# A change to a kernel

A Trainium2 kernel in Tile. Each change is traced through the code before it is run; then its result is given, and at the end why.

## The inputs

From the reference program:

~~~python
D_MODEL = 1024
BATCH = 1
SEQ = 256
DEPTH = 1
ATT_Q_HEADS = 8
ATT_KV_HEADS = 2
ATT_HEAD_DIM = 64
WINDOW = 128
ATT_BLOCK = 128
GLA_HEADS = 4
GLA_DK = 64
GLA_DV = 128
GLA_GATE_RANK = 16
GLA_GATE_NORMALIZER = 16.0
GLA_CHUNK = 64
N_EXPERTS = 32
TOP_K = 4
D_EXPERT = 1024
SWIGLU_LIMIT = 7.0
SWIGLU_ALPHA = 1.702
MOE_BLOCK = 128
NORM_EPS = 1e-6
ATT_WIDTH = ATT_Q_HEADS * ATT_HEAD_DIM
ATT_KV_WIDTH = ATT_KV_HEADS * ATT_HEAD_DIM
GLA_K_WIDTH = GLA_HEADS * GLA_DK
GLA_V_WIDTH = GLA_HEADS * GLA_DV
MIX_WIDTH = ATT_WIDTH + GLA_V_WIDTH
IN_SPLITS = (ATT_WIDTH, ATT_KV_WIDTH, ATT_KV_WIDTH, GLA_K_WIDTH, GLA_K_WIDTH, GLA_V_WIDTH, GLA_V_WIDTH, GLA_GATE_RANK)
IN_WIDTH = 2 * ATT_WIDTH + 2 * ATT_KV_WIDTH + 2 * GLA_K_WIDTH + 2 * GLA_V_WIDTH + GLA_GATE_RANK - ATT_WIDTH
D_FF = 2816
A_HEADS = 8
A_HEAD_DIM = 64
A_WIDTH = A_HEADS * A_HEAD_DIM
MOBA_BLOCK = 256
MOBA_TOPK = 3
Q_CHUNK = 64
G_GROUPS = 8
G_CHUNK = 128
G_WIDTH = 512
G_GROUP_DIM = G_WIDTH // G_GROUPS
def setup_inputs(seed=0):
    out = dict(first_inputs(seed))
    for name, value in second_inputs(seed + 1).items():
        if name != "x":
            out[name + "_2"] = value
    return out
def setup_inputs(seed=0):
    import zlib
    import numpy as np
    out = dict(_drawn_inputs(seed))
    spreads = {}
    factors = {'g_post_mix': 4.626,
     'g_post_ffn': 8.0,
     'g_gla_norm': 2.715,
     'sinks': 4.359,
     'b_router': 3.606,
     'b_mlp1': 7.807,
     'b_mlp2': 8.0,
     'ffn1_norm_2': 2.792,
     'mix_norm_2': 2.812,
     'gmlp_ln_g_2': 8.0,
     'gmlp_ln_b_2': 45.82,
     'gmlp_b_s_2': 3.798,
     'b_gate_2': 8.0,
     'ffn2_norm_2': 3.149}
    for name, (base, spread) in spreads.items():
        noise = np.random.default_rng([zlib.crc32(name.encode()), seed]).standard_normal(out[name].shape)
        drawn = base * np.exp(spread * noise) if base else spread * noise
        out[name] = __import__('jax').numpy.asarray(drawn.astype(out[name].dtype))
    for name, factor in factors.items():
        out[name] = (out[name] * factor).astype(out[name].dtype)
    return out
~~~

## The kernel

This version passes the check below. Parts that the changes do not touch are left out, as marked.

~~~python
from contextlib import ExitStack
import numpy as np
import concourse.bass as bass
import concourse.tile as tile
from concourse import mybir
from concourse.bass import ds
from concourse._compat import with_exitstack
F32 = mybir.dt.float32
F32R = mybir.dt.float32r
BF16 = mybir.dt.bfloat16
I32 = mybir.dt.int32
U32 = mybir.dt.uint32
AF = mybir.ActivationFunctionType
OP = mybir.AluOpType
AX = mybir.AxisListType
ET = mybir.EngineType
T = 256
D = 1024
KD = D // 128
NE = 32
CAP = 64
FF = 2816
NF = FF // 128
EPS = 1e-6
NEG = -3.0e38
GB = 2
NA = 4
NB = 2
NC = 4
ND = 2
IN2 = (6, 7, 8, 9, 0, 1, 2, 3, 4, 5)
@with_exitstack
def body(ctx: ExitStack, tc: tile.TileContext, I, out, dbg=None, n_experts=NE):
    nc = tc.nc
    dbg = dbg or {}
    def dump(name, ap):
        if name in dbg:
            nc.gpsimd.dma_start(dbg[name], ap)
    const = ctx.enter_context(tc.tile_pool(name="const", bufs=1))
    xpool = ctx.enter_context(tc.tile_pool(name="xres", bufs=2))
    ring = ctx.enter_context(tc.tile_pool(name="ring", bufs=1))
    rst = ctx.enter_context(ExitStack())
    mconst = rst.enter_context(tc.tile_pool(name="mconst", bufs=1))
    b13 = mconst.tile([128, 2 * D], BF16, name="b13")
    oh3 = mconst.tile([128, NE], BF16, name="oh3")
    b2 = mconst.tile([32, D], F32, name="b2")
    psA = ctx.enter_context(tc.tile_pool(name="psA", bufs=4, space=bass.MemoryType.PSUM))
    psW = ctx.enter_context(tc.tile_pool(name="psW", bufs=4, space=bass.MemoryType.PSUM))
    ctx.enter_context(tc.manual_schedule())
    def acc(name):
        return psA.tile([128, 512], F32, name=name, tag="acc")
    def wps(name):
        return psW.tile([128, 512], F32, name=name, tag="w")
    chunks = []
    state = {"loaded": 0}
    slots = [(ring, "chunk", NA, 10 ** 9)] * NA
    slot_of = {}
    tiles = {}
    where = {}
    def add(key, *parts):
        where[key] = len(chunks)
        chunks.append(parts)
    def load_more():
        while state["loaded"] < len(chunks) and slots:
            i = state["loaded"]
            s = slots.pop(0)
            if i >= s[3]:
                continue
            t = s[0].tile([128, 2048], F32, name="chunk", tag=s[1], bufs=s[2])
            tiles[i] = t
            slot_of[i] = s
            for view, src in chunks[i]:
                nc.sync.dma_start(view(t), src)
            state["loaded"] += 1
    def raw(key):
        return tiles[where[key]]
    def done(key):
        slots.append(slot_of[where[key]])
        load_more()
    def more_slots(stack, name, n, limit, side="left"):
        pool = stack.enter_context(tc.tile_pool(name=name, bufs=1, side=side))
        slots.extend([(pool, name, n, limit)] * n)
        load_more()
    def flat(n):
        return lambda t: t[:, :n]
    def cols(nk, n):
        return lambda t: t[:, :nk * n].rearrange("p (k n) -> p k n", n=n)
    def by_k(w, c0, n):
        return w[:, c0:c0 + n].rearrange("(k p) n -> p k n", p=128)
# ... lines 90 to 95 left out
    for key in seq:
# ... lines 97 to 110 left out
    def add_ffn(n):
        g, u, d = (I[f"ffn{n}_w_{s}_2"][0] for s in ("gate", "up", "down"))
        for p in range(NF // 2):
            add(("g", n, p), (cols(KD, 256), by_k(g, p * 256, 256)))
            add(("u", n, p), (cols(KD, 256), by_k(u, p * 256, 256)))
            add(("d", n, p), (cols(2, 1024), d[p * 256:(p + 1) * 256, :].rearrange("(f p) d -> p f d", p=128)))
# ... lines 117 to 128 left out
    x_tok = xpool.tile([128, 2, D], F32, name="x_tok", tag="x")
    nc.sync.dma_start(x_tok, I["x"][0].rearrange("(a p) d -> p a d", p=128))
    vecs = const.tile([128, 128], F32, name="vecs")
# ... lines 132 to 137 left out
        src = I[name] if len(I[name].shape) == 1 else I[name][0]
        nc.scalar.dma_start(vecs[r:r + n, :], src.rearrange("(c p) -> c p", p=128))
        r += n
    cvec = const.tile([32, 128], F32, name="cvec")
# ... lines 142 to 144 left out
    def bcast(name, n, src):
        t = const.tile([128, n], F32, name=name)
        nc.scalar.dma_start(t, bass.AP(tensor=src.tensor, offset=src.offset, ap=[[0, 128], [1, n]]))
        return t
# ... lines 149 to 151 left out
    w_ga = const.tile([128, KD, 16], F32, name="w_ga")
    nc.scalar.dma_start(w_ga, w_in[:, 2304:2320].rearrange("(k p) n -> p k n", p=128))
    w_up = const.tile([32, 256], F32, name="w_up")
# ... lines 155 to 157 left out
    w_rt = const.tile([128, KD, NE], F32, name="w_rt")
    nc.scalar.dma_start(w_rt, I["w_router"][0].rearrange("(k p) n -> p k n", p=128))
    ident = const.tile([128, 128], F32, name="ident")
    ones = const.tile([128, 128], F32, name="ones")
    avg = const.tile([128, 128], F32, name="avg")
    upper = const.tile([128, 128], F32, name="upper")
    strict = const.tile([128, 128], F32, name="strict")
    ublk = const.tile([128, 128], F32, name="ublk")
# ... lines 166 to 168 left out
    nc.gpsimd.affine_select(ident, ones, pat, OP.is_equal, 0.0, base=0, channel_multiplier=-1)
    nc.gpsimd.affine_select(upper, ones, pat, OP.is_ge, 0.0, base=0, channel_multiplier=-1)
    nc.gpsimd.affine_select(strict, ones, pat, OP.is_gt, 0.0, base=0, channel_multiplier=-1)
    nc.vector.tensor_copy(ublk, upper)
    nc.vector.memset(ublk[0:64, 64:128], 0.0)
    over32 = const.tile([128, 1], F32, name="over32")
    nc.vector.memset(over32, 1.0 / 32.0)
    fold = const.tile([128, NE], F32, name="fold")
    for q in range(4):
        nc.vector.tensor_copy(fold[32 * q:32 * q + 32, :], ident[0:32, 0:32])
    ublk_i = const.tile([128, 128], I32, name="ublk_i")
    nc.vector.tensor_copy(ublk_i, ublk)
    zero = const.tile([128, 128], F32, name="zero")
    nc.vector.memset(zero, 0.0)
    mask1 = const.tile([128, 384], F32, name="mask1")
    mask2 = const.tile([128, 384], F32, name="mask2")
# ... lines 185 to 192 left out
    def iota(name, n, base, mult=0):
        t = const.tile([128, n], F32, name=name)
        nc.gpsimd.iota(t, pattern=[[1, n]], base=base, channel_multiplier=mult,
                       allow_small_or_imprecise_dtypes=True)
        return t
# ... lines 198 to 200 left out
    tokid = const.tile([128, 2], F32, name="tokid")
    nc.gpsimd.iota(tokid, pattern=[[128, 2]], base=0, channel_multiplier=1, allow_small_or_imprecise_dtypes=True)
    def transpose(dst, src):
        nc.tensor.transpose(dst, src, ident)
    def split(pool, src, shape, name, tag, bufs, hi_view=None):
        hi = pool.tile(shape, F32R, name=name + "h", tag=tag + "h", bufs=bufs)
        lo = pool.tile(shape, F32R, name=name + "l", tag=tag + "l", bufs=bufs)
        nc.scalar.activation(hi, src, AF.Copy)
        nc.vector.tensor_tensor(lo, src, hi.bitcast(F32), op=OP.subtract)
        return hi, lo
    def mm3(ps, wl, xl, nk, first=True, k0=0):
        (wh, wo), (xh, xo) = wl, xl
        for k in range(nk):
            for a, b in ((wh(k), xh[:, k0 + k, :]), (wh(k), xo[:, k0 + k, :]), (wo(k), xh[:, k0 + k, :])):
                nc.tensor.matmul(ps, a, b, start=first, stop=False, skip_group_check=True)
                first = False
    def rsqrt(pool, v, n, name):
        h = pool.tile([128, n], I32, name=name + "h", tag=name + "h", bufs=1)
        y = pool.tile([128, n], F32, name=name, tag=name, bufs=2)
        a = pool.tile([128, n], F32, name=name + "a", tag=name + "a", bufs=1)
        nc.vector.tensor_scalar(h, v.bitcast(I32), 1, None, op0=OP.arith_shift_right)
        nc.vector.tensor_scalar(y.bitcast(I32), h, -1.0, 1597463007.0, op0=OP.mult, op1=OP.add)
        for _ in range(3):
            nc.vector.tensor_tensor(a, y, y, op=OP.mult)
            nc.vector.scalar_tensor_tensor(a, a, -0.5, v, op0=OP.mult, op1=OP.mult)
            nc.vector.scalar_tensor_tensor(y, a, 1.5, y, op0=OP.add, op1=OP.mult)
        return y
    class Rstd:
        def __init__(self, pool, ps):
            self.pool, self.ps = pool, ps
            self.p = None
        def add(self, c, square):
            if self.p is None:
                self.p = self.ps("st")
            g = c % 4
            nc.tensor.matmul(self.p[32 * g:32 * g + 32, :T], avg[:, 0:32], square, start=(c < 4), stop=(c >= 4),
                             tile_position=(0, 32 * g), skip_group_check=True)
        def tokens(self):
            pool = self.pool
            part = pool.tile([128, T], F32, name="part", tag="part", bufs=1)
            nc.vector.tensor_copy(part, self.p[:, :T])
            q = self.ps("st2")
            for b in range(2):
                nc.tensor.matmul(q[:, b:b + 1], part[:, b * 128:(b + 1) * 128], over32[:, 0:1], start=(b == 0),
                                 stop=(b == 1), skip_group_check=True)
            v = pool.tile([128, 2], F32, name="var", tag="var", bufs=1)
            nc.vector.tensor_scalar(v, q[:, 0:2], EPS, None, op0=OP.add)
            self.y = rsqrt(pool, v, 2, "rsq")
            return self.y
        def rows(self):
            u = self.ps("st3")
            for b in range(2):
                nc.tensor.matmul(u[:, b * 128:(b + 1) * 128], self.y[:, b:b + 1].to_broadcast([128, 128]), ident,
                                 start=(b == 0), stop=(b == 1), skip_group_check=True)
            return u[:, :T]
    def gain_split(pool, x, gain):
        hi = pool.tile([128, KD, T], F32R, name="nhi", tag="nhi", bufs=1)
        lo = pool.tile([128, KD, T], F32R, name="nlo", tag="nlo", bufs=1)
        for c in range(KD):
            nc.scalar.activation(hi[:, c, :], x[:, c, :], AF.Copy, scale=gain(c))
            nc.vector.scalar_tensor_tensor(lo[:, c, :], x[:, c, :], gain(c), hi[:, c, :].bitcast(F32),
                                           op0=OP.mult, op1=OP.subtract)
        return hi, lo
    def rstd_of(pool, x):
        sq = pool.tile([128, KD, T], F32, name="sq", tag="sq", bufs=1)
        st = Rstd(pool, acc)
        for c in range(KD):
            if c % 2 == 0:
                nc.scalar.activation(sq[:, c:c + 2, :], x[:, c:c + 2, :], AF.Square)
            st.add(c, sq[:, c, :])
        st.tokens()
        rs = pool.tile([128, T], F32, name="rs", tag="rs", bufs=2)
        nc.vector.tensor_copy(rs, st.rows())
        return rs
    def down3(banks, w, xh, xl, first):
        wh, wl = w
        for c in range(KD):
            o = banks[c // 2][:, (c % 2) * 256:(c % 2) * 256 + 256]
            cs = slice(c * 128, (c + 1) * 128)
            f = first and c % 2 == 0
            for a, b in ((wh[:, cs], xh), (wh[:, cs], xl), (wl[:, cs], xh)):
                nc.tensor.matmul(o, a, b, start=f, stop=False, skip_group_check=True)
                f = False
    def rows2(units, key):
        units.plan(key, lambda t: t[:, 0:1024], False)
        units.plan(key, lambda t: t[:, 1024:2048], True)
    class Attention:
        def __init__(self, pool, qT, kT, v_tok, v_col, mask, sink, hi, lo):
            self.pool, self.qT, self.kT, self.v, self.v_col = pool, qT, kT, v_tok, v_col
            self.mask, self.sink, self.hi, self.lo = mask, sink, hi, lo
            self.S, self.PT = {}, {}
        def scores(self, i):
# ... lines 293 to 300 left out
            S = self.S[i] = pool.tile([128, 2, 384], F32, name="S", tag="S", bufs=2)
            st = pool.tile([128, 5, 2, 2], F32, name="attst", tag="attst", bufs=2)
# ... lines 303 to 324 left out
        def values(self, i):
            S = self.S.pop(i)
            PT = self.pool.tile([128, 2, 3, 128], F32, name="PT", tag="PT", bufs=1)
# ... lines 328 to 345 left out
    class Units:
        def __init__(self, pool, bufs, ahead):
            self.pool, self.bufs, self.ahead = pool, bufs, ahead
            self.items, self.got, self.next = [], {}, 0
        def plan(self, key, view, last, spec=None):
            self.items.append((key, view, last, spec))
        def emit_to(self, n):
            while self.next < min(n, len(self.items)):
                key, view, last, spec = self.items[self.next]
                src = view(raw(key))
                hi = self.pool.tile([128, 1024], F32R, name="uh", tag="uh", bufs=self.bufs)
                lo = self.pool.tile([128, 1024], F32R, name="ul", tag="ul", bufs=self.bufs)
# ... lines 358 to 364 left out
        def get(self, i):
            self.emit_to(i + 1 + self.ahead)
            return self.got.pop(i)
    def wview(n):
        return lambda w: (lambda k: w[:, k * n:(k + 1) * n])
    def pair(u, n=128, off=0):
        h, l = u
        return (lambda k: h[:, k * n + off:k * n + off + 128], lambda k: l[:, k * n + off:k * n + off + 128])
    modT = const.tile([128, 48], F32, name="modT")
    vT = const.tile([128, 128], F32, name="vT")
    gs = const.tile([128, 4, 8], F32, name="gs")
    lbias = const.tile([128, NE], F32, name="lbias")
    xT = xpool.tile([128, KD, T], F32, name="xT", tag="x")
    def whole(j):
        return lambda t: t.rearrange("p (k n) -> p k n", n=256)[:, :, j * 128:(j + 1) * 128]
    def twice(j):
        return lambda t: t.rearrange("p (k n) -> p k n", n=256)[:, :, j * 64:(j + 1) * 64][:, :, None, :] \
            .to_broadcast([128, KD, 2, 64])
    def k128(t):
        return t.rearrange("p (k n) -> p k n", n=128)
    def k264(t):
        return t.rearrange("p (k s n) -> p k s n", s=2, n=64)
    with ExitStack() as ph:
        P = ph.enter_context(tc.tile_pool(name="pre", bufs=1, side="right"))
        mixh = P.tile([128, 8, T], F32R, name="mixh")
        mixl = P.tile([128, 8, T], F32R, name="mixl")
# ... lines 391 to 393 left out
        Y = S0.enter_context(tc.tile_pool(name="h1", bufs=1, side="right"))
        h1h = Y.tile([128, KD, T], F32R, name="h1h")
        h1l = Y.tile([128, KD, T], F32R, name="h1l")
        E = S2.enter_context(tc.tile_pool(name="early", bufs=1, side="right"))
        more_slots(S2, "ring0", 4, KD, side="right")
        sq = E.tile([128, KD, T], F32, name="sq")
# ... lines 400 to 403 left out
        cT = P.tile([128, 8], F32, name="cT")
        nc.vector.tensor_copy(cT, p[:, 128:136])
        ce = P.tile([128, 8], F32, name="ce")
        nc.scalar.activation(ce, cT, AF.Sigmoid)
        cpad = P.tile([128, KD, 32], F32, name="cpad")
# ... lines 409 to 418 left out
        modp = {}
        def modulate(i, ks):
            if 0 in ks:
                modp[i] = acc("modp")
            p = modp[i]
            for k in ks:
                w = raw(("ada", i, k))
                for g in range(4):
                    nc.tensor.matmul(p[32 * g:32 * g + 32, :], cpad[:, k, :], w[:, g * 512:(g + 1) * 512],
                                     start=(k == 0), stop=(k == KD - 1), tile_position=(0, 32 * g))
                done(("ada", i, k))
        def modulated(i):
            ms = P.tile([128, 512], F32, name="ms", tag="ms", bufs=1)
            nc.vector.tensor_copy(ms, modp.pop(i))
            pt = acc("modt")
            for b in range(4):
                transpose(pt[:, b * 128:(b + 1) * 128], ms[:, b * 128:(b + 1) * 128])
            r0 = row["b_ada"] + 16 * i
            nc.vector.tensor_tensor(modT[:, 16 * i:16 * i + 16].rearrange("p (g b) -> p b g", g=4),
                                    pt.rearrange("p (b g r) -> p b g r", b=4, g=4)[:, :, :, 0],
                                    vT[:, r0:r0 + 16].rearrange("p (g b) -> p b g", g=4), op=OP.add)
# ... lines 440 to 456 left out
        for c in range(KD + 1):
            if c < KD:
                t = ts[c] = E.tile([128, T], F32, name="nt", tag="nt", bufs=3)
# ... lines 460 to 464 left out
        Z = S0.enter_context(tc.tile_pool(name="att", bufs=1, side="right"))
        Y = S1.enter_context(tc.tile_pool(name="proj", bufs=1, side="right"))
        U = Units(Y, 3, 2)
# ... lines 468 to 476 left out
        qT = P.tile([128, 4, T], F32, name="qT", tag="qT")
        kT = P.tile([128, 2, T], F32, name="kT", tag="kT")
        gqT = P.tile([128, 2, T], F32, name="gqT", tag="gqT")
        gkT = P.tile([128, 2, T], F32, name="gkT", tag="gkT")
        av = P.tile([128, 2, 128], F32, name="av", tag="av")
        gv = P.tile([128, 2, 512], F32, name="gv", tag="gv")
        sgT = P.tile([128, 4, T], F32, name="sgT", tag="sgT")
        A = Attention(Z, qT, lambda i: kT[:, i // 2, :], av, lambda h: 64 * (h // 4), mask1, sink_b,
                      mixh[:, 0:4, :], mixl[:, 0:4, :])
        def to_tok(src, dst):
            pt = wps("tt")
            for b in range(2):
                transpose(pt[:, b * 128:(b + 1) * 128], src[:, b * 128:(b + 1) * 128])
            nc.vector.tensor_copy(dst, pt[:, :256].rearrange("p (b c) -> p b c", b=2))
        def logit_shift():
            p = wps("lb")
            for k in range(KD):
                nc.tensor.matmul(p[:, 0:NE], modT[:, 24 + k:25 + k].to_broadcast([128, 128]), w_rt[:, k, :],
                                 start=(k == 0), stop=(k == KD - 1))
            nc.vector.tensor_tensor(lbias, p[:, 0:NE], rout_b, op=OP.add)
        def first_biases():
            for n in range(0, 2 * D, 512):
                ns = slice(n, n + 512)
                b1 = Y.tile([32, 512], F32, name="b1", tag="b1", bufs=2)
# ... lines 501 to 503 left out
                for q in (1, 2):
                    bp = Y.tile([32, 512], BF16, name="bp", tag="bp", bufs=2)
# ... lines 506 to 514 left out
        bT = Z.tile([128, 8, 64], F32, name="bT")
        gl = Z.tile([128, 512], F32, name="gl")
        qs, ks, kd, qe = (Z.tile([128, 2, T], F32, name=n) for n in ("qs", "ks", "kd", "qe"))
        dec = Z.tile([128, 8], F32, name="dec")
        AT = Z.tile([128, 4, 2, 128], F32, name="AT")
        nc.gpsimd.memset(AT, 0.0)
        kdt = Z.tile([128, 2, 2, 128], F32, name="kdt")
        sts = Z.tile([128, 3, 2, 256], F32, name="sts")
        nc.gpsimd.memset(sts, 0.0)
        o_sb = Z.tile([128, 2, 4, 128], F32, name="o_sb")
        ss = Z.tile([128, 8], F32, name="ss")
        wgh, wgl = split(Y, w_ga, [128, KD, 16], "wga", "wga", 1)
        def gla_gate():
            pg = wps("gap")
            mm3(pg[0:16, :T], (lambda k: wgh[:, k, :], lambda k: wgl[:, k, :]), (h1h, h1l), KD)
            gaT = P.tile([32, T], F32, name="gaT")
# ... lines 531 to 536 left out
            ge = Z.tile([128, 512], F32, name="ge", tag="gexp", bufs=2)
# ... lines 538 to 542 left out
        def gla_sums():
            pb = wps("bp")
            for j in range(2):
                for b in range(2):
                    nc.tensor.matmul(pb[:, j * 256 + b * 128:j * 256 + (b + 1) * 128],
                                     gl[:, b * 256 + j * 128:b * 256 + (j + 1) * 128], ublk,
                                     start=(j == 0 and b == 0), stop=False, skip_group_check=True)
            nc.vector.tensor_copy(bT, pb.rearrange("p (n t) -> p n t", t=64))
            dump("bT", bT)
            nc.scalar.activation(dec, bT[:, :, 63], AF.Exp)
        def gla_scale():
            def g64(t):
                return t.rearrange("p j (n t) -> p (j n) t", t=64)
            mid = bT[:, :, 31:32].to_broadcast([128, 8, 64])
            last = bT[:, :, 63:64].to_broadcast([128, 8, 64])
            for dst, src, a, b in ((qs, gqT, bT, mid), (ks, gkT, mid, bT), (kd, gkT, last, bT), (qe, gqT, bT, None)):
                t = Z.tile([128, 8, 64], F32, name="gexp", tag="gexp", bufs=2)
# ... lines 560 to 598 left out
        def gla_out(b):
# ... lines 600 to 611 left out
            scr = Z.tile([128, 4, 128], F32, name="scr", tag="gexp", bufs=2)
            nc.scalar.activation(scr, po.rearrange("p (h v) -> p h v", h=4), AF.Square, scale=128.0 ** -0.5)
            nc.vector.tensor_reduce(ss[:, b * 4:b * 4 + 4], scr, axis=AX.X, op=OP.add)
        def gla_norm():
            nc.vector.tensor_scalar(ss, ss, EPS, None, op0=OP.add)
            r = rsqrt(Z, ss, 8, "gr")
            for b in range(2):
                for h in range(4):
                    nc.vector.scalar_tensor_tensor(o_sb[:, b, h, :], o_sb[:, b, h, :], r[:, b * 4 + h:b * 4 + h + 1],
                                                   glan_b, op0=OP.mult, op1=OP.mult)
        def gla_end(h):
            pt = wps("ot")
            for b in range(2):
                transpose(pt[:, b * 128:(b + 1) * 128], o_sb[:, b, h, :])
            of = Z.tile([128, T], F32, name="of", tag="of", bufs=2)
            nc.vector.scalar_tensor_tensor(of, pt[:, :T], 0.5, sgT[:, h, :], op0=OP.mult, op1=OP.mult)
            nc.scalar.activation(mixh[:, 4 + h, :], of, AF.Copy)
            nc.vector.tensor_tensor(mixl[:, 4 + h, :], of, mixh[:, 4 + h, :].bitcast(F32), op=OP.subtract)
        def pieces(*f):
            def run():
                for g in f:
                    g()
            return run
        def m(i, *ks):
            return lambda: modulate(i, ks)
        after = {
# ... lines 638 to 651 left out
        for u in range(19):
# ... lines 653 to 658 left out
            elif u == 6 or 11 <= u < 15:
                tmp = Y.tile([128, T], F32, name="vtmp", tag="vtmp", bufs=2)
# ... lines 661 to 676 left out
        Y = S3.enter_context(tc.tile_pool(name="wout", bufs=1, side="right"))
# ... lines 678 to 682 left out
        U = Units(Y, 2, 1)
# ... lines 684 to 694 left out
    with ExitStack() as ph:
        P = ph.enter_context(tc.tile_pool(name="moe", bufs=1, side="right"))
        RS = ph.enter_context(ExitStack())
        R = RS.enter_context(tc.tile_pool(name="route", bufs=1, side="right"))
        more_slots(rst, "ringc", NC, state["moe_end"])
        hth = P.tile([128, 2, D], F32R, name="hth")
        htl = P.tile([128, 2, D], F32R, name="htl")
        q1 = P.tile([128, 2, NE], F32, name="q1")
        gt2 = P.tile([128, 2, NE, 2], F32, name="gt2")
        nit = P.tile([128, NE], I32, name="nit")
        def select(qsl, n, tag="sel", bufs=2):
            sel = P.tile([128, 2, n, CAP], F32R, name="sel", tag=tag, bufs=bufs)
            for b in range(2):
                nc.vector.tensor_tensor(sel[:, b, 0:n, :], slot1[:, None, :].to_broadcast([128, n, CAP]),
                                        qsl(b).to_broadcast([128, n, CAP]), op=OP.is_equal)
            return sel
        def gather(sel, n, tag="xg", bufs=2):
            xg = P.tile([128, KD, n * CAP], F32, name="xg", tag=tag, bufs=bufs)
            w = n * CAP
            for c in range(0, KD, 2):
                p = wps("xgp")
                f = True
                for a in range(2):
                    for b in range(2):
                        for h in (hth, htl):
                            nc.tensor.matmul(p[:, a * w:(a + 1) * w], h[:, b, (c + a) * 128:(c + a + 1) * 128],
                                             sel[:, b, 0:n, :], start=f, stop=False, skip_group_check=True)
                            f = False
                for a in range(2):
                    nc.scalar.activation(xg[:, c + a, 0:w], p[:, a * w:(a + 1) * w], AF.Identity,
                                         bias=modT[:, 24 + c + a:25 + c + a])
            return xg
        def group_select(gi):
            e0 = gi * GB
            n = min(GB, n_experts - e0)
            return select(lambda b: q1[:, b, e0:e0 + n][:, :, None], n)
        def group(gi):
            sel = group_select(gi)
            return sel, gather(sel, min(GB, n_experts - gi * GB))
        ysq = R.tile([128, KD, T], F32, name="ysq")
        yg = R.tile([128, KD, T], F32, name="yg")
# ... lines 736 to 745 left out
        x1 = xpool.tile([128, KD, T], F32, name="x1", tag="x")
# ... lines 747 to 760 left out
        lpart = R.tile([128, T], F32, name="lpart")
# ... lines 762 to 767 left out
        rt = R.tile([128, 2, NE], F32, name="rt")
# ... lines 769 to 778 left out
        v8 = R.tile([128, 2, 8], F32, name="v8")
        i8 = R.tile([128, 2, 8], U32, name="i8")
        if8 = R.tile([128, 2, 8], F32, name="if8")
# ... lines 782 to 786 left out
        oh = R.tile([128, 2, 4, NE], F32, name="oh")
        M = R.tile([128, 2, NE], F32, name="M")
# ... lines 789 to 799 left out
        ex = R.tile([128, 2, 4], F32, name="ex")
        es = R.tile([128, 2, 2], F32, name="esum")
# ... lines 802 to 811 left out
        cur = sel0, gather(sel0, min(GB, n_experts))
        og = R.tile([128, 2, 4, NE], F32, name="og")
# ... lines 814 to 820 left out
        ni = R.tile([128, 2, NE], F32, name="ni")
# ... lines 822 to 826 left out
        gd = R.tile([128, 2, NE], F32, name="gd")
        gT = P.tile([32, T], F32, name="gT")
# ... lines 829 to 836 left out
        o_ps = [acc("moe_o") for _ in range(4)]
        def o_view(c):
            return o_ps[c // 2][:, (c % 2) * 256:(c % 2) * 256 + 256]
        def slots_of(e, sel, j, tg, sg):
            pm = wps("pm")
            for b in range(2):
                for c in range(2):
                    nc.tensor.matmul(pm[64 * c:64 * c + 64, 0:2], sel[:, b, j, :].bitcast(F32), gt2[:, b, e, :],
                                     start=(b == 0), stop=(b == 1), skip_group_check=True)
            nc.vector.tensor_copy(tg, pm[:, 0:2])
            if sg is not None:
                nc.vector.tensor_scalar(sg, iota_t, pm[:, 0:1], None, op0=OP.is_equal)
        def up_start(e):
            us = [wps("u0"), wps("u1")]
            for r in range(2):
                for c in range(2):
                    nc.tensor.matmul(us[r][64 * c:64 * c + 64, :], oh3[:, e:e + 1].to_broadcast([128, CAP]),
                                     b13[:, (2 * r + c) * 512:(2 * r + c + 1) * 512], start=True, stop=False,
                                     skip_group_check=True)
            return us
        def up_k(us, e, k, xg, j):
            w = raw(("m1", e, k))
            for r in range(2):
                for c in range(2):
                    nc.tensor.matmul(us[r][64 * c:64 * c + 64, :], xg[:, k, j * CAP:(j + 1) * CAP],
                                     w[:, (2 * r + c) * 512:(2 * r + c + 1) * 512], start=False,
                                     stop=(k == KD - 1), skip_group_check=True)
        def up(e, *xs):
            us = [up_start(e) for _ in xs]
            for k in range(KD):
                for u, (xg, j) in zip(us, xs):
                    up_k(u, e, k, xg, j)
            return us
        def glu(us):
            a_sb = P.tile([128, 2, 256], F32, name="a_sb", tag="a_sb", bufs=2)
            for r in range(2):
                uv = us[r].rearrange("p (f s) -> p f s", s=2)
                g = P.tile([128, 256], F32, name="g", tag="g", bufs=2)
                s = P.tile([128, 256], F32, name="s", tag="s", bufs=2)
                l = P.tile([128, 256], F32, name="l", tag="l", bufs=2)
                nc.vector.tensor_scalar(g, uv[:, :, 0], 7.0, None, op0=OP.min)
                nc.scalar.activation(s, g, AF.Sigmoid, scale=1.702)
                nc.vector.tensor_scalar(l, uv[:, :, 1], -7.0, 7.0, op0=OP.max, op1=OP.min)
                nc.vector.tensor_tensor(g, g, s, op=OP.mult)
                nc.vector.scalar_tensor_tensor(a_sb[:, r, :], l, 1.0, g, op0=OP.add, op1=OP.mult)
            return a_sb
        def turn(a_sb, aT):
            pt = wps("apt")
            for r in range(2):
                for h in range(2):
                    transpose(pt[:, (2 * r + h) * 128:(2 * r + h + 1) * 128], a_sb[:, r, h * 128:(h + 1) * 128])
                nc.scalar.activation(aT[:, r * 256:(r + 1) * 256], pt[:, r * 256:(r + 1) * 256], AF.Copy)
        def down(e, *xs):
            yps = [wps("yp") for _ in xs]
            for fb in range(8):
                w = raw(("m2", e, fb // 2))
                r, c, h = fb // 4, (fb // 2) % 2, fb % 2
                for yp, (aT, _, _) in zip(yps, xs):
                    for dh in range(2):
                        nc.tensor.matmul(yp[64 * dh:64 * dh + 64, :],
                                         aT[:, (2 * r + h) * 128 + c * 64:(2 * r + h) * 128 + (c + 1) * 64],
                                         w[:, (fb % 2) * 1024 + dh * 512:(fb % 2) * 1024 + (dh + 1) * 512],
                                         start=(fb == 0), stop=(fb == 7), skip_group_check=True)
            for yp, (_, tg, sg) in zip(yps, xs):
                yh = P.tile([128, 512], F32R, name="yh", tag="yh", bufs=1)
                yl = P.tile([128, 512], F32R, name="yl", tag="yl", bufs=1)
                nc.scalar.activation(yh, yp, AF.Copy, scale=tg[:, 1:2])
                nc.vector.scalar_tensor_tensor(yl, yp, tg[:, 1:2], yh.bitcast(F32), op0=OP.mult, op1=OP.subtract)
                for dd in range(4):
                    for dh in range(2):
                        p = slice(64 * dh, 64 * dh + 64)
                        for y in (yh, yl):
                            nc.tensor.matmul(o_view(dh * 4 + dd), y[p, dd * 128:(dd + 1) * 128], sg[p, :],
                                             start=False, stop=False, skip_group_check=True)
        NX = T // CAP - 1
        tgx = P.tile([128, NX * 2], F32, name="tgx")
        aTx = P.tile([128, NX * 512], F32, name="aTx")
        def next_slots(e, tg):
            nc.vector.tensor_scalar(q1[:, :, e:e + 1], q1[:, :, e:e + 1], -float(CAP), None, op0=OP.add)
            sel = select(lambda b: q1[:, b, e:e + 1][:, :, None], 1, "sel1", 1)
            slots_of(e, sel, 0, tg, None)
            return gather(sel, 1, "xg1", 1)
        def rows_of(tg):
            sg = P.tile([128, T], F32R, name="sg1", tag="sg1", bufs=1)
            nc.vector.tensor_scalar(sg, iota_t, tg[:, 0:1], None, op0=OP.is_equal)
            return sg
        ng = -(-n_experts // GB)
        for gi in range(ng):
            nxt = None
            for j in range(min(GB, n_experts - gi * GB)):
# ... lines 927 to 929 left out
                tg = P.tile([128, 2], F32, name="tg", tag="tg", bufs=2)
                sg = P.tile([128, T], F32R, name="sg", tag="sg", bufs=2)
                aT = P.tile([128, 512], F32, name="aT", tag="aT", bufs=2)
                slots_of(e, cur[0], j, tg, sg)
                more = nc.values_load(nit[0:1, e:e + 1], min_val=0, max_val=NX)
                with tc.If(more > 0) as cmp:
                    x1g = next_slots(e, tgx[:, 0:2])
                    us, vs = up(e, (cur[1], j), (x1g, 0))
                    a_sb, a1 = glu(us), glu(vs)
                    turn(a_sb, aT)
                    turn(a1, aTx[:, 0:512])
                    with tc.If(more > 1):
                        with tc.For_i(1, more, 1) as it:
                            a1 = glu(up(e, (next_slots(e, tgx[:, ds(it * 2, 2)]), 0))[0])
                            aT1 = P.tile([128, 512], F32, name="aT1", tag="aT1", bufs=1)
                            turn(a1, aT1)
                            nc.vector.tensor_copy(aTx[:, ds(it * 512, 512)], aT1)
                with cmp.Else():
                    turn(glu(up(e, (cur[1], j))[0]), aT)
                if e == 0:
                    for c in range(KD):
                        nc.tensor.matmul(o_view(c), b2[:, c * 128:(c + 1) * 128], gT, start=(c % 2 == 0), stop=False,
                                         skip_group_check=True)
                for k in range(KD):
                    done(("m1", e, k))
                with tc.If(more > 0) as cmp:
                    down(e, (aT, tg, sg), (aTx[:, 0:512], tgx[:, 0:2], rows_of(tgx[:, 0:2])))
                    with tc.If(more > 1):
                        with tc.For_i(1, more, 1) as it:
                            tg1 = P.tile([128, 2], F32, name="tg1", tag="tg1", bufs=1)
                            aT1 = P.tile([128, 512], F32, name="aT1", tag="aT1", bufs=1)
                            nc.vector.tensor_copy(tg1, tgx[:, ds(it * 2, 2)])
                            nc.vector.tensor_copy(aT1, aTx[:, ds(it * 512, 512)])
                            down(e, (aT1, tg1, rows_of(tg1)))
                with cmp.Else():
                    down(e, (aT, tg, sg))
                for k in range(4):
                    done(("m2", e, k))
            cur = nxt
        rst.close()
        E = ph.enter_context(tc.tile_pool(name="moe_end", bufs=1, side="right"))
        osq = E.tile([128, KD, T], F32, name="osq")
        og = E.tile([128, KD, T], F32, name="og2")
# ... lines 973 to 981 left out
        x2 = xpool.tile([128, KD, T], F32, name="x2", tag="x")
# ... lines 983 to 987 left out
    with ExitStack() as ph:
        P = ph.enter_context(tc.tile_pool(name="blk2", bufs=1, side="right"))
        U = Units(P, 5, 3)
        def halves(key):
            U.plan(key, whole(0), False, k128)
            U.plan(key, whole(1), True, k128)
        def rows2(key):
            U.plan(key, lambda t: t[:, 0:1024], False)
            U.plan(key, lambda t: t[:, 1024:2048], True)
        order = {}
        def reg(name):
            order[name] = len(U.items)
# ... lines 1000 to 1016 left out
        def ffn(n, x, gain, seq, x_out):
# ... lines 1018 to 1020 left out
            for kind, f in seq:
                if kind == "gu":
# ... lines 1023 to 1027 left out
                    gu = P.tile([128, 2, T], F32, name="gu", tag="gu", bufs=2)
                    s = P.tile([128, T], F32, name="fs", tag="fs", bufs=2)
# ... lines 1030 to 1064 left out
        def vcol(name):
            return lambda c: vT[:, row[name] + c:row[name] + c + 1]
        x3 = xpool.tile([128, KD, T], F32, name="x3", tag="x")
# ... lines 1068 to 1070 left out
        with ExitStack() as mx:
            Q = mx.enter_context(tc.tile_pool(name="mix2", bufs=1, side="right"))
            ath = Q.tile([128, 4, T], F32R, name="ath")
            atl = Q.tile([128, 4, T], F32R, name="atl")
            gmh = Q.tile([128, 4, T], F32R, name="gmh")
            gml = Q.tile([128, 4, T], F32R, name="gml")
            gts = Q.tile([128, 16, T], F32, name="gts")
            hb = Q.tile([128, 16], F32, name="hb")
            nc.vector.tensor_scalar(hb, vT[:, row["b_gate_2"]:row["b_gate_2"] + 16], 0.5, None, op0=OP.mult)
            m2 = mx.enter_context(ExitStack())
            W = m2.enter_context(tc.tile_pool(name="mix2a", bufs=1, side="right"))
            q2 = W.tile([128, 4, T], F32, name="q2")
            k2 = W.tile([128, 4, T], F32, name="k2")
            v2 = W.tile([128, 2, 512], F32, name="v2")
            m3 = m2.enter_context(ExitStack())
            W3 = m3.enter_context(tc.tile_pool(name="mix2b", bufs=1, side="right"))
            lng = W3.tile([128, 512], F32, name="lng")
            lnb = W3.tile([128, 512], F32, name="lnb")
            for t, s in ((lng, I["gmlp_ln_g_2"]), (lnb, I["gmlp_ln_b_2"])):
                nc.gpsimd.dma_start(t, bass.AP(tensor=s.tensor, offset=s.offset, ap=[[0, 128], [1, 512]]))
            bs = W3.tile([32, 128], F32, name="bs")
            nc.vector.memset(bs, 0.0)
            nc.gpsimd.dma_start(bs[0:8, :], I["gmlp_b_s_2"][0])
            ug = W3.tile([128, 4, T], F32, name="ug")
            vg = W3.tile([128, 2, 512], F32, name="vg")
            def gelu(dst, z):
                t = W3.tile([128, T], F32, name="ge1", tag="ge1", bufs=2)
                nc.scalar.activation(t, z, AF.Square)
                nc.vector.tensor_scalar(t, t, 0.044715, 1.0, op0=OP.mult, op1=OP.add)
                nc.vector.tensor_tensor(t, t, z, op=OP.mult)
                nc.scalar.activation(t, t, AF.Tanh, scale=0.7978845608028654)
                nc.vector.tensor_scalar(t, t, 0.5, 0.5, op0=OP.mult, op1=OP.add)
                nc.vector.tensor_tensor(dst, t, z, op=OP.mult)
            def to_tok2(src, dst):
                pt = wps("tt2")
                for b in range(2):
                    transpose(pt[:, b * 128:(b + 1) * 128], src[:, b * 128:(b + 1) * 128])
                nc.vector.tensor_copy(dst, pt[:, :256].rearrange("p (b c) -> p b c", b=2))
            tr = []
            rs = None
            for j in IN2:
                for a in range(2):
# ... lines 1113 to 1119 left out
                    elif kind == 2:
                        tmp = W3.tile([128, T], F32, name="vt2", tag="vt2", bufs=2)
                        nc.vector.tensor_tensor(tmp, ps[:, :T], rs, op=OP.mult)
                        tr.append((tmp, v2[:, :, i * 128:(i + 1) * 128]))
                    else:
                        z = W3.tile([128, T], F32, name="z", tag="z", bufs=2)
# ... lines 1126 to 1128 left out
                        else:
                            tmp = W3.tile([128, T], F32, name="vt2", tag="vt2", bufs=2)
# ... lines 1131 to 1136 left out
                if j == IN2[0]:
                    wsT = P.tile([128, 2, 8, 128], F32, name="wsT", tag="sq", bufs=1)
                    ws, wT = wsT[:, 0], wsT[:, 1]
                    nc.gpsimd.dma_start(ws, I["gmlp_w_s_2"][0].rearrange("g i j -> i g j"))
                if j == IN2[5]:
# ... lines 1142 to 1147 left out
                    bn = W3.tile([128, 2, 6], F32, name="bn")
                    mv = W3.tile([128, 2, 2], F32, name="mv")
# ... lines 1150 to 1152 left out
                    var = W3.tile([128, 2], F32, name="lvar")
# ... lines 1154 to 1162 left out
            for i in range(4):
# ... lines 1164 to 1173 left out
                t = W3.tile([128, T], F32, name="gmt", tag="gmt", bufs=2)
# ... lines 1175 to 1179 left out
            W3 = m2.enter_context(tc.tile_pool(name="mix2c", bufs=1, side="right"))
            A = Attention(W3, q2, lambda i: k2[:, i, :], v2, lambda h: 64 * h, mask2, None, ath, atl)
# ... lines 1182 to 1195 left out
            W = mx.enter_context(tc.tile_pool(name="mix2d", bufs=1, side="right"))
            mgh = W.tile([128, KD, T], F32R, name="mgh")
            mgl = W.tile([128, KD, T], F32R, name="mgl")
# ... lines 1199 to 1216 left out
            x4 = xpool.tile([128, KD, T], F32, name="x4", tag="x")
# ... lines 1218 to 1224 left out
        x5 = xpool.tile([128, KD, T], F32, name="x5", tag="x")
        ffn(2, x4, vcol("ffn2_norm_2"), seq2, x5)
        dump("x5T", x5)
        sq = P.tile([128, KD, T], F32, name="sqf", tag="sq", bufs=1)
# ... lines 1229 to 1231 left out
        for c in range(KD):
# ... lines 1233 to 1235 left out
            t = P.tile([128, T], F32, name="nt", tag="nt", bufs=2)
# ... lines 1237 to 1240 left out
        o_tok = P.tile([128, 2, D], F32, name="o_tok", tag="sq", bufs=1)
# ... lines 1242 to 1249 left out
_INS = ['x', 'c', 'w_ada', 'b_ada', 'g_pre_mix', 'g_post_mix', 'g_pre_ffn', 'g_post_ffn', 'w_in', 'w_gla_gate_up',
# ... lines 1251 to 1254 left out
_OUTS = [((1, 256, 1024), 'float32')]
def kernel(**inputs):
# ... lines 1257 to 1260 left out
    for name in _INS:
        a = np.ascontiguousarray(inputs[name])
        arrays[f"in_{name}_dram"] = a
        args[name] = nc.dram_tensor(f"in_{name}_dram", a.shape, mybir.dt.from_np(a.dtype), kind="ExternalInput").ap()
    shape, dtype = _OUTS[0]
    out = nc.dram_tensor("out_0_dram", shape, mybir.dt.from_np(np.dtype(dtype)), kind="ExternalOutput").ap()
# ... lines 1267 to 1271 left out
~~~

## The check

Each version is built for the chip and then run in the instruction-level simulator with its race detector on. The run must end, and the outputs must be finite and agree with the reference within bounds. A version can fail by a data race, a semaphore race, a deadlock, NaN or inf, wrong values, a read of memory that it has not written, or a refusal by the build. The simulator fills memory that was never written with NaN and refuses most reads of bytes that still belong to an earlier tile. Tile gives a tile its slot at its first write; tiles of one tag take their slots in the order in which the code first writes them, while other ready work may be reordered; a deadlock over slots is found when the kernel is built.

## Change 1, to the kernel above

~~~diff
--- before.py
+++ after.py
@@ -708,8 +708,9 @@
                 nc.vector.tensor_tensor(sel[:, b, 0:n, :], slot1[:, None, :].to_broadcast([128, n, CAP]),
                                         qsl(b).to_broadcast([128, n, CAP]), op=OP.is_equal)
             return sel
-        def gather(sel, n, tag="xg", bufs=2):
-            xg = P.tile([128, KD, n * CAP], F32, name="xg", tag=tag, bufs=bufs)
+        def gather(sel, n, xg=None):
+            if xg is None:
+                xg = P.tile([128, KD, n * CAP], F32, name="xg", tag="xg", bufs=2)
             w = n * CAP
             for c in range(0, KD, 2):
                 p = wps("xgp")
@@ -846,27 +847,18 @@
             nc.vector.tensor_copy(tg, pm[:, 0:2])
             if sg is not None:
                 nc.vector.tensor_scalar(sg, iota_t, pm[:, 0:1], None, op0=OP.is_equal)
-        def up_start(e):
-            us = [wps("u0"), wps("u1")]
+        def up_start(us, e):
             for r in range(2):
                 for c in range(2):
                     nc.tensor.matmul(us[r][64 * c:64 * c + 64, :], oh3[:, e:e + 1].to_broadcast([128, CAP]),
                                      b13[:, (2 * r + c) * 512:(2 * r + c + 1) * 512], start=True, stop=False,
                                      skip_group_check=True)
-            return us
-        def up_k(us, e, k, xg, j):
-            w = raw(("m1", e, k))
+        def up_k(us, w, k, xg, j):
             for r in range(2):
                 for c in range(2):
                     nc.tensor.matmul(us[r][64 * c:64 * c + 64, :], xg[:, k, j * CAP:(j + 1) * CAP],
                                      w[:, (2 * r + c) * 512:(2 * r + c + 1) * 512], start=False,
                                      stop=(k == KD - 1), skip_group_check=True)
-        def up(e, *xs):
-            us = [up_start(e) for _ in xs]
-            for k in range(KD):
-                for u, (xg, j) in zip(us, xs):
-                    up_k(u, e, k, xg, j)
-            return us
         def glu(us):
             a_sb = P.tile([128, 2, 256], F32, name="a_sb", tag="a_sb", bufs=2)
             for r in range(2):
@@ -886,40 +878,54 @@
                 for h in range(2):
                     transpose(pt[:, (2 * r + h) * 128:(2 * r + h + 1) * 128], a_sb[:, r, h * 128:(h + 1) * 128])
                 nc.scalar.activation(aT[:, r * 256:(r + 1) * 256], pt[:, r * 256:(r + 1) * 256], AF.Copy)
-        def down(e, *xs):
-            yps = [wps("yp") for _ in xs]
-            for fb in range(8):
-                w = raw(("m2", e, fb // 2))
-                r, c, h = fb // 4, (fb // 2) % 2, fb % 2
-                for yp, (aT, _, _) in zip(yps, xs):
-                    for dh in range(2):
-                        nc.tensor.matmul(yp[64 * dh:64 * dh + 64, :],
-                                         aT[:, (2 * r + h) * 128 + c * 64:(2 * r + h) * 128 + (c + 1) * 64],
-                                         w[:, (fb % 2) * 1024 + dh * 512:(fb % 2) * 1024 + (dh + 1) * 512],
-                                         start=(fb == 0), stop=(fb == 7), skip_group_check=True)
-            for yp, (_, tg, sg) in zip(yps, xs):
-                yh = P.tile([128, 512], F32R, name="yh", tag="yh", bufs=1)
-                yl = P.tile([128, 512], F32R, name="yl", tag="yl", bufs=1)
-                nc.scalar.activation(yh, yp, AF.Copy, scale=tg[:, 1:2])
-                nc.vector.scalar_tensor_tensor(yl, yp, tg[:, 1:2], yh.bitcast(F32), op0=OP.mult, op1=OP.subtract)
-                for dd in range(4):
-                    for dh in range(2):
-                        p = slice(64 * dh, 64 * dh + 64)
-                        for y in (yh, yl):
-                            nc.tensor.matmul(o_view(dh * 4 + dd), y[p, dd * 128:(dd + 1) * 128], sg[p, :],
-                                             start=False, stop=False, skip_group_check=True)
+        def down_q(yp, w, q, aT):
+            r, c = q // 2, q % 2
+            for h in range(2):
+                for dh in range(2):
+                    nc.tensor.matmul(yp[64 * dh:64 * dh + 64, :],
+                                     aT[:, (2 * r + h) * 128 + c * 64:(2 * r + h) * 128 + (c + 1) * 64],
+                                     w[:, h * 1024 + dh * 512:h * 1024 + (dh + 1) * 512],
+                                     start=(q + h == 0), stop=(q + h == 4), skip_group_check=True)
+        def spread(yp, tg, sg):
+            yh = P.tile([128, 512], F32R, name="yh", tag="yh", bufs=1)
+            yl = P.tile([128, 512], F32R, name="yl", tag="yl", bufs=1)
+            nc.scalar.activation(yh, yp, AF.Copy, scale=tg[:, 1:2])
+            nc.vector.scalar_tensor_tensor(yl, yp, tg[:, 1:2], yh.bitcast(F32), op0=OP.mult, op1=OP.subtract)
+            for dd in range(4):
+                for dh in range(2):
+                    p = slice(64 * dh, 64 * dh + 64)
+                    for y in (yh, yl):
+                        nc.tensor.matmul(o_view(dh * 4 + dd), y[p, dd * 128:(dd + 1) * 128], sg[p, :],
+                                         start=False, stop=False, skip_group_check=True)
         NX = T // CAP - 1
-        tgx = P.tile([128, NX * 2], F32, name="tgx")
-        aTx = P.tile([128, NX * 512], F32, name="aTx")
-        def next_slots(e, tg):
+        tgx = P.tile([128, 2], F32, name="tgx")
+        aTx = P.tile([128, 512], F32, name="aTx")
+        xgx = P.tile([128, KD, CAP], F32, name="xgx")
+        def next_slots(e):
             nc.vector.tensor_scalar(q1[:, :, e:e + 1], q1[:, :, e:e + 1], -float(CAP), None, op0=OP.add)
             sel = select(lambda b: q1[:, b, e:e + 1][:, :, None], 1, "sel1", 1)
-            slots_of(e, sel, 0, tg, None)
-            return gather(sel, 1, "xg1", 1)
+            slots_of(e, sel, 0, tgx, None)
+            gather(sel, 1, xgx)
         def rows_of(tg):
             sg = P.tile([128, T], F32R, name="sg1", tag="sg1", bufs=1)
             nc.vector.tensor_scalar(sg, iota_t, tg[:, 0:1], None, op0=OP.is_equal)
             return sg
+        def further(e):
+            next_slots(e)
+            us = [wps("u0"), wps("u1")]
+            up_start(us, e)
+            def load(key):
+                w = P.tile([128, 2048], F32, name="wx", tag="wx", bufs=1)
+                for view, src in chunks[where[key]]:
+                    nc.sync.dma_start(view(w), src)
+                return w
+            for k in range(KD):
+                up_k(us, load(("m1", e, k)), k, xgx, 0)
+            turn(glu(us), aTx)
+            yp = wps("yp")
+            for q in range(4):
+                down_q(yp, load(("m2", e, q)), q, aTx)
+            spread(yp, tgx, rows_of(tgx))
         ng = -(-n_experts // GB)
         for gi in range(ng):
             nxt = None
@@ -932,39 +938,44 @@
                 aT = P.tile([128, 512], F32, name="aT", tag="aT", bufs=2)
                 slots_of(e, cur[0], j, tg, sg)
                 more = nc.values_load(nit[0:1, e:e + 1], min_val=0, max_val=NX)
-                with tc.If(more > 0) as cmp:
-                    x1g = next_slots(e, tgx[:, 0:2])
-                    us, vs = up(e, (cur[1], j), (x1g, 0))
-                    a_sb, a1 = glu(us), glu(vs)
-                    turn(a_sb, aT)
-                    turn(a1, aTx[:, 0:512])
-                    with tc.If(more > 1):
-                        with tc.For_i(1, more, 1) as it:
-                            a1 = glu(up(e, (next_slots(e, tgx[:, ds(it * 2, 2)]), 0))[0])
-                            aT1 = P.tile([128, 512], F32, name="aT1", tag="aT1", bufs=1)
-                            turn(a1, aT1)
-                            nc.vector.tensor_copy(aTx[:, ds(it * 512, 512)], aT1)
-                with cmp.Else():
-                    turn(glu(up(e, (cur[1], j))[0]), aT)
+                us = [wps("u0"), wps("u1")]
+                vs = [wps("v0"), wps("v1")]
+                up_start(us, e)
+                for h in range(2):
+                    ks = range(4 * h, 4 * h + 4)
+                    for k in ks:
+                        up_k(us, raw(("m1", e, k)), k, cur[1], j)
+                    if h:
+                        a_sb = glu(us)
+                    with tc.If(more > 0):
+                        if h == 0:
+                            next_slots(e)
+                            up_start(vs, e)
+                        for k in ks:
+                            up_k(vs, raw(("m1", e, k)), k, xgx, 0)
+                        if h:
+                            turn(glu(vs), aTx)
+                    for k in ks:
+                        done(("m1", e, k))
+                turn(a_sb, aT)
                 if e == 0:
                     for c in range(KD):
                         nc.tensor.matmul(o_view(c), b2[:, c * 128:(c + 1) * 128], gT, start=(c % 2 == 0), stop=False,
                                          skip_group_check=True)
-                for k in range(KD):
-                    done(("m1", e, k))
-                with tc.If(more > 0) as cmp:
-                    down(e, (aT, tg, sg), (aTx[:, 0:512], tgx[:, 0:2], rows_of(tgx[:, 0:2])))
+                yp = wps("yp")
+                for q in range(4):
+                    down_q(yp, raw(("m2", e, q)), q, aT)
+                spread(yp, tg, sg)
+                with tc.If(more > 0):
+                    yp = wps("yp")
+                    for q in range(4):
+                        down_q(yp, raw(("m2", e, q)), q, aTx)
+                    spread(yp, tgx, rows_of(tgx))
                     with tc.If(more > 1):
-                        with tc.For_i(1, more, 1) as it:
-                            tg1 = P.tile([128, 2], F32, name="tg1", tag="tg1", bufs=1)
-                            aT1 = P.tile([128, 512], F32, name="aT1", tag="aT1", bufs=1)
-                            nc.vector.tensor_copy(tg1, tgx[:, ds(it * 2, 2)])
-                            nc.vector.tensor_copy(aT1, aTx[:, ds(it * 512, 512)])
-                            down(e, (aT1, tg1, rows_of(tg1)))
-                with cmp.Else():
-                    down(e, (aT, tg, sg))
-                for k in range(4):
-                    done(("m2", e, k))
+                        with tc.For_i(1, more, 1):
+                            further(e)
+                for q in range(4):
+                    done(("m2", e, q))
             cur = nxt
         rst.close()
         E = ph.enter_context(tc.tile_pool(name="moe_end", bufs=1, side="right"))
~~~

### Trace

1. The hunks, in order.
 - `gather` loses `tag`/`bufs` and takes an optional `xg`; the tag "xg1" goes.
 - `up_start` takes `us`; `up_k` takes `w`; `up` goes (PSUM tag "w", 4 slots).
 - `down` becomes `down_q` (one m2 chunk) and `spread` (tags yh, yl, banks `o_ps`).
 - `tgx` shrinks to [128,2] and `aTx` to [128,512]; `xgx` [128,8,64] is new.
 - `next_slots(e)` writes `tgx` and `xgx`.
 - `further(e)` is new: it reloads weights into "wx" [128,2048], bufs=1, by `nc.sync` DMA.
 - The expert loop is cut into halves of four chunks, with `us`, `vs`, two short `If` blocks, and earlier `done` calls.
 - The down part runs the base round outside the `If`, then round 1, then `For_i` over `further`.

2. `gather` arguments. `gather(sel0, min(GB, n_experts))` and the call in `group` pass two arguments, so `xg` is None and a tile of tag "xg" is made as before. `gather(sel, 1, xgx)` gives w = 64 and writes `xgx[:, c+a, 0:64]` for c = 0,2,4,6 and a = 0,1: all eight rows of k. `up_k` with j=0 reads `xg[:, k, 0:64]`. Every byte read is written first by ScalarE in the same `next_slots`. Covered.

3. `down_q` indices. Formerly fb ran 0..7 with r = fb//4, c = (fb//2)%2, h = fb%2 and chunk fb//2. Now q = fb//2, r = q//2, c = q%2, h inner.
 - First trip q=0,h=0: aT columns 0..63, w columns 0..1023, start true because 0+0 == 0.
 - Middle q=2,h=1: r=1, c=0, aT (2+1)*128 = 384..447, w 1024..2047; this matches fb=5.
 - Last q=3,h=1: aT 448..511, stop true since 3+1 == 4; no other pair sums to 4.
 Start is raised once for dh=0 (partitions 0-63) and once for dh=1 (64-127). The Trainium skill says first_mm clears bits over the bank times the quadrants written, so the two halves do not clear each other. Same arithmetic as the old loop.

4. `up_start` and split accumulation. `us` starts before the first `If`, takes k=0..3, then k=4..7 with stop at k=7. Between them the `If` runs matmuls for `pm`, `xgp` and `vs`. Could a start there clear the bits of `us`? Each PSUM tile is [128,512] fp32 = 2048 bytes, one bank, and live tiles hold different banks, so no zero region reaches `us`. `skip_group_check=True` is on the matmuls concerned.

5. PSUM slots of tag "w" (4), with the branch taken.
 - `pm` of `slots_of` is read by `tensor_copy` and `tensor_scalar`, then freed.
 - `u0`,`u1` are first written by `up_start(us, e)`: 2 held.
 - h=0 `If`: `pm` takes a third; four `xgp` go through the two free slots, each freed by its two ScalarE reads; then `v0`,`v1` are first written: 4 held.
 - h=1: `glu(us)` stands before the `If` and reads both us banks, so they free.
 - Inside: `up_k(vs)`, `glu(vs)`, then `apt` takes a freed slot.
 - After it: `turn(a_sb, aT)` takes one `apt`, then `yp`.
 Would the order wedge, given `vs` is made by `tile()` before `pm` and `xgp`? A slot is given at the first write, which comes after the last `xgp` in code order, so `vs` does not sit on banks early. With `glu(us)` inside or after that `If`, `apt` would still find v0/v1 freed by `glu(vs)`. No cycle.

6. Branch not taken. `vs` is written only under `more > 0` and read only under the same test on the same `more`. `tgx`, `aTx`, `xgx` likewise: all writers and readers lie under it. So no unwritten PSUM or SBUF read follows. How Tile accounts for a slot first written in one `If` and last read in another is builder behaviour; it must treat accesses in a branch as accesses, as it does for `aTx` in the old two-block form.

7. SBUF tags. `a_sb` has 2 bufs: the base `a_sb` is live over the h=1 `If`, `glu(vs)` takes the second, and `turn` frees both. `g`,`s`,`l` have 2 bufs and are consumed inside `glu`. `yh`,`yl` (bufs 1) are read by the o matmuls before the next `spread` writes them. `sg1` and `sel1` are one-slot and used one at a time.

8. Ring. `done(("m1", e, k))` now comes after each half rather than after all eight. Does any later line read a chunk past its `done`? h=0: `us` and `vs` both use k=0..3 before the four `done` calls; h=1 the same for 4..7. m2 chunks are read by the base round and round 1 before their `done`. `further` needs both sets again when m1 is already released, and it does not use `raw`: it loads its own copy from `chunks[where[key]]`. The `done` order is unchanged in index order, so slot reuse within each tag stays first in, first out, and `raw("m2", e, q)` is loaded at least as early as before.

9. `further` as a possible deadlock. Twelve "wx" tiles share one slot: each DMA waits for the matmuls of the previous one, which depend only on earlier loads. SP holds earlier prefetch DMAs in front of these; each waits for reads of chunks already passed to `done`, all earlier in code than the loop. The m2 `done` calls come after the `If`. No wait points forward. One round uses `pm`, `xgp`, then u0,u1, `apt`, `yp`: at most 3 held at once.

10. Round count and values. Suppose `more` = 3. Base uses q1; round 1 subtracts 64; `For_i(1, 3, 1)` runs twice, subtracting 64 each: rounds 2 and 3. With `more` = 1 the inner `If` is skipped. Old code did the same subtractions. Does q1's change reach the next group's selection? It changes column e only, and group gi+1 reads columns of later experts. Each round's `tgx`, `xgx`, `aTx` is consumed by `spread` before the next `next_slots`, and the back edge carries an all-engine barrier. The sum order in `o_ps` does not change.

11. `e == 0` initialisation of `o_view` with start=True precedes the first `spread`. For each bank only the even c raises start. Unchanged relative order, and no partial sum is lost.

12. New operands. The wx DMA is DRAM to SBUF fp32 from SP, no cast, with the views the ring already uses. `tgx` passed whole matches `tg`; `tg[:, 1:2]` is a [128,1] scale. The `more` register must exist on SP for the branch; `values_load` names no engine subset.

13. Space. Out: aTx 6144 to 2048, xg1 2048, aT1 2048 and tg1. In: xgx 2048, wx 8192. Net about +2 KiB per partition. The total includes left-out tiles and cannot be formed; printed tiles of this phase leave room by a rough count.

14. Weighing. No fault was found. The riskiest new access is `vs`, first written in one `If` and read in the next with all four banks in use; the line `a_sb = glu(us)` before the second `If`, together with slot assignment at first write, closes it. What remains is builder handling of that split tile, of DMAs inside the loop, and the unseen space margin. The version is expected to pass.

Verdict before the run: it passes the check (chance of passing: 80 in 100).

### Result

The version deadlocked.

~~~text
DeadlockException: Deadlock detected!
Tile pm_2109 (needed by I-2104, BassTileConditionalBlock from kernel.py::950) is waiting for a slot of tag 'w' of pool 'psW' (bufs=4); only 2 of that tag's slots are held (by u0_2080, u1_2081), but this control-flow block can't start until as many are free as its body uses.
If the tiles on a line above must be live at the same time, raise bufs= for their tag or give some of them another tag.
  line 1278, in kernel: with tile.TileContext(nc) as tc:
~~~

## Trying a fix

The message says the conditional block of line 950, I-2104, cannot start: its body needs tag "w" slots for `pm_2109` and others, and `u0_2080`, `u1_2081` hold two of four. Line 950 is `with tc.If(more > 0):`; `next_slots` belongs to its h=0 pass. That body first writes one `pm`, four `xgp`, then `v0` and `v1`: seven tiles. Step 5 let them pass through two free slots one by one, but slots are demanded at entry. `up_start(us, e)` comes first, and `glu(us)`, the last reader, stands after that block, so neither side can move. Hoisting `up_start` out of the old `If` set this off. The five short-lived tiles must finish before `us` is written; a separate `If` there keeps the halves and leaves only `v0`, `v1` for the h=0 block.

~~~diff
--- before.py
+++ after.py
@@ -941,4 +941,6 @@
                 us = [wps("u0"), wps("u1")]
                 vs = [wps("v0"), wps("v1")]
+                with tc.If(more > 0):
+                    next_slots(e)
                 up_start(us, e)
                 for h in range(2):
@@ -950,5 +952,4 @@
                     with tc.If(more > 0):
                         if h == 0:
-                            next_slots(e)
                             up_start(vs, e)
                         for k in ks:
~~~

The new block meets no held "w" tile, so all four slots can be free. The h=0 block then needs two beside `us`; the h=1 block needs one for `apt` after `glu(us)` frees two. The down blocks start after the base `yp` is read. `a_sb` needs one of two slots there. Remaining risks are `vs` living across two blocks, the unseen SBUF total with `wx`, and one more branch per expert. Passing is more likely than not. Chance of passing: 77 in 100.

The patched version passed the check.

The run confirms that the block of line 950 can start once `next_slots(e)` has an `If` of its own; the patched version was not run on a chip. The patch cures the fault. It gives up placing the round-1 selection and gather after the first four base chunks, and adds one more branch per expert. The run does not show how many slots a block claims; it is not one for each tile, since the new block writes five tiles of a tag that has four slots.

## Why change 1 failed

The deciding rule comes from the message: a control-flow block starts only when as many slots of a tag are free as its body uses beyond those that its own tiles already hold. Tile schedules an `If` as a discrete unit. Before the change, `next_slots` and `up` stood together inside one `If`, and no printed line held a tile of that tag open across its start.

On a chip. The build stops while the instructions are being ordered, so no program exists and nothing reaches a chip.

The trace in hindsight. Step 5 went wrong. It passed four `xgp` "through the two free slots, each freed by its two ScalarE reads" and concluded "No cycle", as if the `If` could start with only two slots free and turn them over one tile at a time, as in straight-line code. Nothing checked how a block claims slots. The printed code gave the warning: `us` is open across the block, `vs` leaves it live, and `next_slots(e)` adds more tiles of the same four-slot tag.

Step 5's aside that `glu(us)` could stand inside or after the second `If` fails too: `us` and `vs` would hold all four slots at that block's start, while its body needs one for `apt`.

Step 9's "at most 3 held at once" is the same tile-by-tile count; it did no harm, since the patched version keeps `further` and passes. Step 14 leaned on `a_sb = glu(us)`, which comes after the failing block.

To carry over. When a change keeps tiles of a pool's tag open across a Tile control-flow block, count that tag's slots held at the block's start by tiles that the body does not use, and compare the rest with the slots the whole body uses (at most as many as the tag has), including tiles that stay live after it, not with a tile-by-tile turnover.
